# A change to a kernel

A Trainium2 kernel in Tile. Each change is traced through the code before it is run; then its result is given, and at the end why.

## The inputs

From the reference program:

~~~python
D_MODEL = 1024
BATCH = 1
SEQ = 1024
DEPTH = 1
DEC_BATCH = 8
DEC_SEQ = 8
PAST_LEN = 8192
PAGE_SIZE = 128
N_HEADS_A = 4
HEAD_K = 128
HEAD_V = 128
QK_W = N_HEADS_A * HEAD_K
WIDTH_A = N_HEADS_A * HEAD_V
QKV_W = 2 * QK_W + WIDTH_A
CONV_W = 4
CHUNK = 64
POOL_WINDOWS = (2, 4, 8, 16)
N_POOL_GROUPS = 4
POOL_GROUP = 128
WIDTH_B = N_POOL_GROUPS * POOL_GROUP
POOL_HIST = 15
D_FF = 4 * D_MODEL
EPS = 1e-6
IN_SPLITS = (QK_W, QK_W, WIDTH_A, WIDTH_A, N_HEADS_A, N_HEADS_A, WIDTH_B, D_MODEL, D_MODEL)
IN_W = 2 * QK_W + 2 * WIDTH_A + 2 * N_HEADS_A + WIDTH_B + 2 * D_MODEL
kernel_name = 'hybrid_gdn_pool_decoder_step'
_drawn_inputs = setup_inputs
def setup_inputs(seed: int = 0) -> dict:
    key = jax.random.key(seed)
    ks = jax.random.split(key, 24)
    f32 = jnp.float32
    def nrm(k, shape, scale):
        return jax.random.normal(k, shape, f32) * scale
    dt = jnp.exp(jax.random.uniform(ks[8], (DEPTH, N_HEADS_A), f32, math.log(1e-3), math.log(1e-1)))
    return {
        'x_prompt': nrm(ks[0], (BATCH, SEQ, D_MODEL), 1.0),
        'x_sample': nrm(ks[1], (DEC_BATCH, DEC_SEQ, D_MODEL), 1.0),
        'state_conv': nrm(ks[2], (DEPTH, DEC_BATCH, CONV_W - 1, QKV_W), 1.0),
        'state_pool': nrm(ks[3], (DEPTH, DEC_BATCH, POOL_HIST, WIDTH_B), 1.0),
        'state_ssm': nrm(ks[4], (DEPTH, DEC_BATCH, N_HEADS_A, HEAD_K, HEAD_V), 0.5),
        'w_in': nrm(ks[5], (DEPTH, D_MODEL, IN_W), D_MODEL ** -0.5),
        'w_conv': nrm(ks[6], (DEPTH, CONV_W, QKV_W), CONV_W ** -0.5),
        'a_log': jnp.log(jax.random.uniform(ks[7], (DEPTH, N_HEADS_A), f32, 1.0, 16.0)),
        'dt_bias': dt + jnp.log(-jnp.expm1(-dt)),
        'w_onorm': 1.0 + nrm(ks[9], (DEPTH, HEAD_V), 0.02),
        'w_pool_mix': nrm(ks[10], (DEPTH, N_POOL_GROUPS, POOL_GROUP, POOL_GROUP), POOL_GROUP ** -0.5),
        'pool_scale': 1.0 + nrm(ks[11], (DEPTH, WIDTH_B), 0.02),
        'w_a_out': nrm(ks[12], (DEPTH, WIDTH_A, D_MODEL), WIDTH_A ** -0.5),
        'w_b_out': nrm(ks[13], (DEPTH, WIDTH_B, D_MODEL), WIDTH_B ** -0.5),
        'w_o': nrm(ks[14], (DEPTH, D_MODEL, D_MODEL), D_MODEL ** -0.5),
        'g_attn': 1.0 + nrm(ks[15], (DEPTH, D_MODEL), 0.02),
        'g_mlp': 1.0 + nrm(ks[16], (DEPTH, D_MODEL), 0.02),
        'w_up': nrm(ks[17], (DEPTH, D_MODEL, D_FF), D_MODEL ** -0.5),
        'w_down': nrm(ks[18], (DEPTH, D_FF, D_MODEL), D_FF ** -0.5),
        'g_final': 1.0 + nrm(ks[19], (D_MODEL,), 0.02),
    }
def setup_inputs(seed=0):
    import zlib
    import numpy as np
    out = dict(_drawn_inputs(seed))
    spreads = {}
    factors = {'w_onorm': 8.0, 'pool_scale': 6.136, 'g_mlp': 3.396, 'g_final': 2.846}
    for name, (base, spread) in spreads.items():
        noise = np.random.default_rng([zlib.crc32(name.encode()), seed]).standard_normal(out[name].shape)
        drawn = base * np.exp(spread * noise) if base else spread * noise
        out[name] = jnp.asarray(drawn.astype(out[name].dtype))
    for name, factor in factors.items():
        out[name] = (out[name] * factor).astype(out[name].dtype)
    return out
~~~

## The kernel

This version passes the check below. Parts that the changes do not touch are left out, as marked.

~~~python
from collections import deque
from heapq import heappop, heappush
from contextlib import ExitStack
import numpy as np
import concourse.bass as bass
import concourse.tile as tile
from concourse import mybir
F32 = mybir.dt.float32
F32R = mybir.dt.float32r
BF16 = mybir.dt.bfloat16
I32 = mybir.dt.int32
AF = mybir.ActivationFunctionType
# ... lines 13 to 15 left out
P = 128
D = 1024
KD = D // P
NT = 1088
NP = 1024
TBS = [(0, 384), (384, 384), (768, 320)]
# ... lines 22 to 24 left out
EPS = 1e-6
WINS = (2, 4, 8, 16)
HIST = 15
CT, CB = 544, 272
G, ORDER = 8, (0, 3, 2, 1, 4, 5, 6)
MAGIC = 1597463007.0
# ... lines 31 to 35 left out
C_CNT = 1160
C_W = 1186
C_ID = C_W
def constants():
# ... lines 40 to 54 left out
    at = C_CNT
# ... lines 56 to 59 left out
class Builder:
# ... lines 61 to 63 left out
    def name(self, s):
        self.n += 1
        return f"{s}_{self.n}"
    def tr(self, out, in_, k=P):
        self.nc.tensor.transpose(out=out, in_=in_, identity=self.ident[0:k, 0:k])
    def rsqrt(self, x, cols):
        v = self.nc.vector
        y = self.sm.tile([P, cols], F32, name=self.name("rs"), tag=f"rs{cols}", bufs=4)
        t = self.sm.tile([P, cols], F32, name=self.name("rt"), tag=f"rt{cols}", bufs=2)
        v.tensor_scalar(out=y.bitcast(I32), in0=x.bitcast(I32), scalar1=-0.5, scalar2=MAGIC,
                        op0=ALU.mult, op1=ALU.add)
        for _ in range(3):
            v.tensor_mul(t, y, y)
            v.scalar_tensor_tensor(out=t, in0=t, scalar=-0.5, in1=x, op0=ALU.mult, op1=ALU.mult)
            v.scalar_tensor_tensor(out=y, in0=t, scalar=1.5, in1=y, op0=ALU.add, op1=ALU.mult)
        return y
# ... lines 80 to 86 left out
        for _ in range(3):
            v.scalar_tensor_tensor(out=t, in0=y, scalar=z, in1=y, op0=ALU.mult, op1=ALU.mult)
            v.scalar_tensor_tensor(out=y, in0=t, scalar=1.5, in1=y, op0=ALU.add, op1=ALU.mult)
    def load(self, src, kb, pool=None):
# ... lines 91 to 98 left out
    def weights(self, src, kb, hi=None, lo=None, raw=None, pool=None, early=False):
# ... lines 100 to 105 left out
            hi, lo = self.wtile("wh"), self.wtile("wl")
# ... lines 107 to 113 left out
    def wtile(self, tag):
# ... lines 115 to 117 left out
        return self.wp.tile([P, D], F32R, name=self.name(tag), tag=tag, bufs=2)
    def mm3(self, ps, wh, wl, xh, xl, first, last):
        mm = self.nc.tensor.matmul
        mm(ps, lhsT=wh, rhs=xh, start=first, stop=False)
        mm(ps, lhsT=wh, rhs=xl, start=False, stop=False)
        mm(ps, lhsT=wl, rhs=xh, start=False, stop=last)
# ... lines 124 to 129 left out
    def gemm_steps(self, w, sub, x, tb, nk=KD):
        n = TBS[tb][1]
        ps = self.psmm()
# ... lines 133 to 140 left out
    def drain(self, steps):
# ... lines 142 to 146 left out
    def pump(self, pe, side=0):
# ... lines 148 to 163 left out
    def build(self):
        tc, nc = self.tc, self.nc
        with ExitStack() as ctx, ExitStack() as ctx2:
            self.cp = ctx.enter_context(tc.tile_pool(name="cp", bufs=1))
            self.sm = ctx.enter_context(tc.tile_pool(name="sm", bufs=1))
            self.wp = ctx.enter_context(tc.tile_pool(name="wp", bufs=1))
# ... lines 170 to 191 left out
            with tc.tile_pool(name="p0", bufs=1, reuse_waits="tile") as self.p0:
                self.start()
            with tc.tile_pool(name="g", bufs=1, reuse_waits="tile") as self.g:
# ... lines 195 to 201 left out
                for kind in range(3):
                    self.drain(self.conv(0, kind, *self.first[kind][1:], qkv))
# ... lines 204 to 215 left out
            right = lambda nm, to: to.enter_context(tc.tile_pool(name=nm, bufs=1, side="right", reuse_waits="tile"))
            ctxx = ExitStack()
            self.X = right("X", ctxx)
            with tc.tile_pool(name="mx", bufs=1, side="right", reuse_waits="tile") as self.mx:
# ... lines 220 to 229 left out
            with tc.tile_pool(name="pu", bufs=1, space=PSUM, reuse_waits="tile") as self.pu:
# ... lines 231 to 240 left out
    def tmp(self):
        return self.st.tile([P, 544], F32, name=self.name("tmp"), tag="tmp", bufs=5)
    def start(self):
# ... lines 244 to 252 left out
        for t in range(NCH):
            rows = P if t < 8 else 64
            x = self.p0.tile([P, D], F32, name=self.name("x"), tag="x", bufs=9)
            src = a["x_prompt"][0, t * P:(t + 1) * P, :] if t < 8 else a["x_sample"].rearrange("b t d -> (b t) d")
# ... lines 257 to 263 left out
        ps = self.psch()
# ... lines 265 to 270 left out
        self.first = [self.weights(None, KD, raw=raws[0], early=True), self.weights(None, KD, raw=raws[1], early=True),
                      self.weights(None, KD, raw=raws[2], hi=extra[0], lo=extra[1], early=True)]
# ... lines 273 to 290 left out
        ps = self.psch()
# ... lines 292 to 308 left out
        ps = self.psch()
# ... lines 310 to 313 left out
        ps = self.psch()
# ... lines 315 to 325 left out
    def stats1(self, tb):
        nc, ss = self.nc, self.ss
        n = TBS[tb][1]
        tiles = self.tiles1(tb)
        rstd = self.sm.tile([P, 3], F32, name=self.name("rstd"), tag="rs3", bufs=4)
        for j, (t, rows) in enumerate(tiles):
            junk = self.p0.tile([P, D], BF16, name=self.name("junk"), tag="junk", bufs=1)
            nc.scalar.activation(out=junk[0:rows, :], in_=self.xt[t][0:rows, :], func=AF.Square,
                                 accum_out=ss[0:rows, t:t + 1])
            self.rsqrt1(rstd[0:rows, j:j + 1], ss[0:rows, t:t + 1], 1.0 / D, EPS)
        psr = self.psch()
        for j, (t, rows) in enumerate(tiles):
# ... lines 338 to 341 left out
    def norm1(self, tb):
        nc = self.nc
        t0, n = TBS[tb]
        tiles = self.tiles1(tb)
# ... lines 346 to 349 left out
        for k in range(KD):
# ... lines 351 to 359 left out
            if k % 4 == 0:
                xs = self.p0.tile([P, 4, 384], F32, name=self.name("xs"), tag="xs", bufs=2)
# ... lines 362 to 371 left out
    def gates(self):
        nc, a, v = self.nc, self.a, self.nc.vector
        A = self.g.tile([P, 512], F32, name="ga_", tag="o", bufs=2)
        B = self.g.tile([P, 512], F32, name="gb_", tag="o", bufs=2)
# ... lines 376 to 383 left out
        for tb, (t0, n) in enumerate(TBS):
# ... lines 385 to 390 left out
        ps = self.pstr()
        for c in range(NCH):
            rows = P if c < 8 else 64
# ... lines 394 to 431 left out
        ps = self.psch()
# ... lines 433 to 445 left out
        ps = self.psch()
# ... lines 447 to 453 left out
        ps = self.psch()
# ... lines 455 to 459 left out
    def projected(self, m, tag, w):
        R = self.rp.tile([P, 1115], F32, name=self.name("R"), tag=tag, bufs=2)
# ... lines 462 to 465 left out
    def keep(self, state, tb, ps):
        nc = self.nc
        _, R, Rs = state
        t0, n = TBS[tb]
# ... lines 470 to 535 left out
    def prepare(self, h, qkv):
# ... lines 537 to 540 left out
        rows = lambda t, w: t[0:P * 512].rearrange("(p c) -> p c", c=512)[:, 0:w]
# ... lines 542 to 562 left out
        for r, src in zip(out, (qkv[2], qkv[2], qkv[3])):
# ... lines 564 to 575 left out
        for _ in zip(*grow):
            self.pump(600, 600)
        return out
    def gt(self, tag, nb, bufs=2):
# ... lines 580 to 585 left out
        ps = self.pstr()
# ... lines 587 to 591 left out
    def products(self, h, qT, kT, c0, nb):
# ... lines 593 to 599 left out
        sq = self.sm.tile([P, 2, nb], F32, name=self.name("sqk"), tag=f"sqk{nb}", bufs=2)
# ... lines 601 to 608 left out
        def squares(src, which):
            ps = self.pstr()
            for i in range(nb):
                self.tr(bl(ps, i), ch(src, i))
            for i in range(nb):
                junk = g.tile([P, P], BF16, name=self.name("jk"), tag="jk", bufs=1)
                nc.scalar.activation(out=junk, in_=bl(ps, i), func=AF.Square, accum_out=sq[:, which, i:i + 1])
            return ps
        squares(qT, 0)
        ps = squares(kT, 1)
# ... lines 619 to 651 left out
        ps = self.pstr()
# ... lines 653 to 657 left out
        ps = self.pstr()
# ... lines 659 to 664 left out
        ps = self.pstr()
# ... lines 666 to 672 left out
        ps = self.pstr()
# ... lines 674 to 685 left out
        ps = self.pstr()
# ... lines 687 to 691 left out
        ps = self.pstr()
# ... lines 693 to 697 left out
    def chain(self, h, qT, kT, prep):
# ... lines 699 to 703 left out
        S = None
        for r in prep[0:2]:
            c0, nb, kd, vs, qk, U, br2, rq = (r[k] for k in ("c0", "nb", "kd", "vs", "qk", "U", "br2", "rq"))
            o = g.tile([P, 512], F32, name=self.name("o"), tag="o", bufs=2)
            for i in range(nb):
# ... lines 709 to 711 left out
                if c:
# ... lines 713 to 715 left out
                    rt = small("rt")
# ... lines 717 to 719 left out
                    nc.scalar.activation(out=qs, in_=p1[:, P:2 * P], func=AF.Copy, scale=self.eG[:, c, h:h + 1])
                    self.pump(1000, 1200)
                else:
                    rt = vs[:, b]
                p2 = self.psch()
                nc.tensor.matmul(p2[:, 0:P], lhsT=U[:, b], rhs=rt, start=True, stop=True)
# ... lines 726 to 730 left out
                Sn = small("S")
                if c:
                    v.scalar_tensor_tensor(out=Sn, in0=S, scalar=self.eGL[:, c, h:h + 1], in1=p3[:, 0:P],
# ... lines 734 to 736 left out
                S = Sn
# ... lines 738 to 744 left out
            self.side.appendleft(("out", self.normed(h, c0, nb, o, rq)))
        nc.gpsimd.dma_start(out=self.o["ssm_prompt"][0, 0, h], in_=S)
        while any(n == "out" for n, _ in self.side):
            self.pump(2000, 1000)
    def small(self, tag, bufs=2):
# ... lines 750 to 752 left out
    def samples(self, h, qT, kT, r):
# ... lines 754 to 759 left out
        v.tensor_copy(kq[:, :, 0, :], kT[:, NP:NT].rearrange("p (b t) -> p b t", t=8))
        v.tensor_copy(kq[:, :, 1, :], qT[:, NP:NT].rearrange("p (b t) -> p b t", t=8))
        yield 500
        ps = self.pstr()
# ... lines 764 to 775 left out
        for s in range(2):
            self.tr(p1[:, s * P:(s + 1) * P], kqS[:, s, :])
        rt = small("rs", 1)
        v.scalar_tensor_tensor(out=rt, in0=p1[:, 0:P], scalar=self.neG[:, 8, h:h + 1], in1=vs, op0=ALU.mult, op1=ALU.add)
        qs = small("qss", 1)
        nc.scalar.activation(out=qs, in_=p1[:, P:2 * P], func=AF.Copy, scale=self.eG[:, 8, h:h + 1])
        yield 300
        p2 = self.pstr()
        nc.tensor.matmul(p2[:, 0:P], lhsT=U, rhs=rt, start=True, stop=True)
# ... lines 785 to 804 left out
    def normed(self, h, c0, nb, o, rq):
        nc, v, g = self.nc, self.nc.vector, self.g
        so = self.sm.tile([P, nb], F32, name=self.name("so"), tag=f"so{nb}", bufs=2)
        for i in range(nb):
            junk = g.tile([P, P], BF16, name=self.name("jo"), tag="jo", bufs=1)
            nc.scalar.activation(out=junk, in_=o[:, i * P:(i + 1) * P], func=AF.Square, accum_out=so[:, i:i + 1])
        yield 100
        v.scalar_tensor_tensor(out=so, in0=so, scalar=1.0 / P, in1=rq[:, 1, :], op0=ALU.mult, op1=ALU.mult)
        v.tensor_scalar(out=so, in0=so, scalar1=EPS, scalar2=None, op0=ALU.add)
        f = self.rsqrt(so, nb)
# ... lines 815 to 819 left out
        ps = self.pstr()
        for i in range(nb):
            self.tr(ps[:, i * P:(i + 1) * P], o[:, i * P:(i + 1) * P])
        n = 64 if c0 == 8 else nb * P
        t = self.wide([512])
        nc.scalar.activation(out=t[:, 0:n], in_=ps[:, 0:n], func=AF.Copy, scale=self.honorm[:, 0:1])
        nc.sync.dma_start(out=self.on_d[h, :, c0 * P:c0 * P + n], in_=t[:, 0:n])
        yield 100
    def conv_out(self):
        nc = self.nc
        for q in range(3):
            ps = self.pstr()
            for j in range(4):
                self.tr(ps[0:27, j * P:(j + 1) * P], self.tails[:, q * 4 + j, :])
            t = self.g.tile([P, 512], F32, name=self.name("cvo"), tag="ot", bufs=2)
            nc.vector.tensor_copy(t[0:27, :], ps[0:27, :])
            cs = slice(q * 512, (q + 1) * 512)
            nc.gpsimd.dma_start(out=self.o["conv_prompt"][0, 0, :, cs], in_=t[0:3, :])
            nc.gpsimd.dma_start(out=self.o["conv_sample"][0, :, :, cs].rearrange("b t c -> (b t) c"), in_=t[3:27, :])
            yield 600
    def gate(self, dst, col, m):
        nc = self.nc
        w = self.weights(self.w_in(col + m * P), KD)
        for tb, (t0, n) in enumerate(TBS):
            ps = yield from self.gemm_steps(w, 0, self.hT, tb)
            t = self.tmp()
            nc.scalar.activation(out=t[:, 0:n], in_=ps, func=AF.Tanh, scale=0.5)
            if dst is self.tz_d:
                nc.vector.scalar_tensor_tensor(out=t[:, 0:n], in0=t[:, 0:n], scalar=1.0, in1=ps, op0=ALU.add,
                                               op1=ALU.mult)
            nc.sync.dma_start(out=dst[m, :, t0:t0 + n], in_=t[:, 0:n])
    def pool_branch(self):
# ... lines 852 to 858 left out
        def tick():
            nonlocal ticks
            ticks += 1
            if pend and pend[0][0] <= ticks and next(pend[0][1], None) is None:
                pend.popleft()
        for gi, win in reversed(list(enumerate(WINS))):
            cnt = C_CNT + sum(WINS[:gi]) - gi
            w = self.weights(self.w_in(2056 + gi * P), KD)
            A, B = self.big(), self.big()
# ... lines 868 to 871 left out
            for tb, (t0, n) in enumerate(TBS):
                ps = self.gemm(w, 0, self.hT, tb)
                np_ = min(n, NP - t0)
                nc.scalar.copy(out=A[:, HIST + t0:HIST + t0 + np_], in_=ps[:, 0:np_])
# ... lines 876 to 878 left out
            nc.gpsimd.tensor_copy(pt[:, gi, 0:15], A[:, NP:NP + 15])
            nc.gpsimd.tensor_copy(pt[:, gi, 15:79].rearrange("p (b t) -> p b t", t=8), As[:, :, HIST:23])
            L = HIST + NP
            src, srcs, step = A, As, 1
            other, others = B, Bs
            Cc = self.big() if win > 2 else None
            Cs = self.mx.tile([P, 8, 23], F32, name=self.name("Cs"), tag="As", bufs=4) if win > 2 else None
            while step < win:
                lo = 2 * step - 1
                v.tensor_tensor(out=other[:, lo:L], in0=src[:, lo:L], in1=src[:, lo - step:L - step], op=ALU.add)
                v.tensor_tensor(out=others[:, :, lo:23], in0=srcs[:, :, lo:23], in1=srcs[:, :, lo - step:23 - step],
                                op=ALU.add)
                if src is A:
                    src, srcs, other, others = other, others, Cc, Cs
                else:
                    src, srcs, other, others = other, others, src, srcs
                step *= 2
            pl = self.big()
            v.scalar_tensor_tensor(out=pl[:, win - 1:NP], in0=src[:, HIST + win - 1:L], scalar=1.0 / win,
                                   in1=A[:, HIST + win - 1:L], op0=ALU.mult, op1=ALU.subtract)
            v.tensor_tensor(out=pl[:, 0:win - 1], in0=src[:, HIST:HIST + win - 1], in1=C[:, cnt:cnt + win - 1],
                            op=ALU.mult)
            v.tensor_tensor(out=pl[:, 0:win - 1], in0=pl[:, 0:win - 1], in1=A[:, HIST:HIST + win - 1],
                            op=ALU.subtract)
            v.scalar_tensor_tensor(out=pl[:, NP:NT].rearrange("p (b t) -> p b t", t=8), in0=srcs[:, :, HIST:23],
                                   scalar=1.0 / win, in1=As[:, :, HIST:23], op0=ALU.mult, op1=ALU.subtract)
            pend.append((ticks + 3, self.pool_mix(gi, wm, pl)))
# ... lines 906 to 908 left out
        for f in self.rest:
            for i, _ in enumerate(f):
                if i % KD == KD - 1:
# ... lines 912 to 915 left out
        ps = self.psch()
        for gi in range(4):
            self.tr(ps[0:79, gi * P:(gi + 1) * P], pt[:, gi, :])
# ... lines 919 to 922 left out
    def pool_mix(self, gi, wm, pl):
        nc, v = self.nc, self.nc.vector
        hi, lo = self.big(F32R), self.big(F32R)
        for tb, (t0, n) in enumerate(TBS):
            ps = self.psch()
            nc.tensor.matmul(ps[:, 0:n], lhsT=wm[:, gi * P:(gi + 1) * P], rhs=pl[:, t0:t0 + n], start=True, stop=True)
            nc.scalar.activation(out=hi[:, t0:t0 + n], in_=ps[:, 0:n], func=AF.Copy, scale=self.p_scale(gi))
            v.scalar_tensor_tensor(out=lo[:, t0:t0 + n], in0=ps[:, 0:n], scalar=self.p_scale(gi),
                                   in1=hi[:, t0:t0 + n].bitcast(F32), op0=ALU.mult, op1=ALU.subtract)
# ... lines 932 to 934 left out
    def sub(self, tiles):
        return lambda k, tb: tuple(t[:, TBS[tb][0]:TBS[tb][0] + TBS[tb][1]] for t in tiles[k])
    def split(self, hi, lo, f, eng=None):
        self.nc.scalar.copy(out=hi, in_=f)
        (eng or self.nc.vector).tensor_tensor(out=lo, in0=f, in1=hi.bitcast(F32), op=ALU.subtract)
    def gate_z(self, h):
# ... lines 941 to 944 left out
        for tb, (t0, n) in enumerate(TBS):
            on, t = self.tmp(), self.tmp()
            nc.gpsimd.dma_start(out=on[:, 0:n], in_=self.on_d[h, :, t0:t0 + n])
            nc.gpsimd.dma_start(out=t[:, 0:n], in_=self.tz_d[h, :, t0:t0 + n])
            v.tensor_tensor(out=on[:, 0:n], in0=on[:, 0:n], in1=t[:, 0:n], op=ALU.mult)
            self.split(hi[:, t0:t0 + n], lo[:, t0:t0 + n], on[:, 0:n])
        self.oa.append((hi, lo))
    def outs(self):
# ... lines 953 to 955 left out
        for m in range(KD):
            w = self.weights([self.a[k][0, :, m * P:(m + 1) * P] for k in ("w_a_out", "w_b_out")], KD)
            for tb, (t0, n) in enumerate(TBS):
                u = []
                for i, (x, d) in enumerate(((self.oa, self.ta_d), (self.ob, self.tb_d))):
                    wk = [t[:, 4 * i:4 * i + 4, :] for t in w]
                    t = self.tmp()
                    nc.sync.dma_start(out=t[:, 0:n], in_=d[m, :, t0:t0 + n])
                    ps = self.gemm(wk, 0, self.sub(x), tb, 4)
                    v.scalar_tensor_tensor(out=t[:, 0:n], in0=t[:, 0:n], scalar=1.0, in1=ps, op0=ALU.add, op1=ALU.mult)
                    u.append(t)
                v.tensor_tensor(out=u[0][:, 0:n], in0=u[0][:, 0:n], in1=u[1][:, 0:n], op=ALU.add)
                for c in range(2):
                    lo, hi = max(t0, c * CT), min(t0 + n, (c + 1) * CT)
                    if lo < hi:
                        g = self.mg[c][m // 2]
                        at = slice(lo - c * CT, hi - c * CT)
                        self.split(g[0][:, m % 2, at], g[1][:, m % 2, at], u[0][:, lo - t0:hi - t0])
    def place(self, at, dt):
        pool, n = at
        return {"X": self.X, "Y": self.Y}[pool].tile([P, NT], dt, name=self.name("z"), tag=f"z{n}", bufs=1)
    def slot(self, until, dt=F32R):
        at = heappop(self.places)[1]
        heappush(self.places, (until, at))
        return self.place(at, dt)
    def pp(self, tag="b1"):
        return self.pu.tile([P, 2, 512], F32, name=self.name("pp"), tag=tag, bufs={"b1": 2}.get(tag, 1))
    def ppn(self):
        self.npp = getattr(self, "npp", -1) + 1
        return self.pp(("b1", "b2", "b1", "b3")[self.npp % 4])
    def halves(self, t):
        return t.rearrange("p (b t) -> p b t", b=2)
    def project(self, c):
        nc, v = self.nc, self.nc.vector
        ops = [tuple(self.slot(2 * q - 12).rearrange("p (k t) -> p k t", k=4) for _ in range(2)) for q in range(7)]
        self.B.append(ops)
        home = (self.fp, "tq") if c == 0 else (self.st, "acc")
        acc = home[0].tile([P, CT], F32, name=self.name("acc"), tag=home[1], bufs=1)
        cols = slice(c * CT, (c + 1) * CT)
        for i in range(KD):
            kt, j = i // 2, i % 2
            m = kt + 4 * j
# ... lines 998 to 1003 stand in the diff
                    xh, xl = (t[:, k % 2, b * CB:(b + 1) * CB] for t in self.mg[c][k // 2])
                    self.mm3(ps[:, b, 0:CB], w[0][:, k, :], w[1][:, k, :], xh, xl, k == 0, k == KD - 1)
            if c == 1 and i in (1, 4):
                self.norm2(0, self.acc0, i == 4)
            v.scalar_tensor_tensor(out=self.halves(x), in0=ps[:, :, 0:CB], scalar=0.5, in1=self.halves(x),
                                   op0=ALU.mult, op1=ALU.add)
            nc.gpsimd.dma_start(out=self.x1_d[m, :, cols], in_=x)
            if j == 0:
                F = self.fp.tile([P, 7, CB], F32, name=self.name("F"), tag="F", bufs=1)
            nc.scalar.activation(out=F[:, 2 * j:2 * j + 2, :], in_=self.halves(x), func=AF.Copy, scale=self.g_mlp(m))
            if i == 0:
                nc.scalar.activation(out=acc, in_=x, func=AF.Square)
            else:
# ... lines 1017 to 1035 stand in the diff
            self.acc1 = acc
    def norm2(self, c, acc, second):
        nc, v = self.nc, self.nc.vector
        cuts = [(b, j, min(P, CB - j * P)) for b in range(2) for j in range(3)]
        if not second:
            ss = self.sm.tile([P, 6], F32, name=self.name("ss2"), tag="ms6", bufs=2)
            v.memset(ss, 1.0)
            ps = self.pp()[:, 0, :]
            for n, (b, j, rows) in enumerate(cuts):
                nc.tensor.matmul(ps[0:rows, n:n + 1], lhsT=acc[:, b * CB + j * P:b * CB + j * P + rows],
                                 rhs=self.one, start=True, stop=True)
            for n, (b, j, rows) in enumerate(cuts):
                v.tensor_scalar(out=ss[0:rows, n:n + 1], in0=ps[0:rows, n:n + 1], scalar1=1.0 / D, scalar2=EPS,
                                op0=ALU.mult, op1=ALU.add)
            self.rstd2 = self.rsqrt(ss, 6)
            return
        ps = self.pp()
        for n, (b, j, rows) in enumerate(cuts):
            self.tr(ps[:, b, j * P:j * P + rows], self.rstd2[0:rows, n:n + 1].broadcast_to([rows, P]), rows)
        nc.scalar.copy(out=self.halves(self.rb[:, c * CT:(c + 1) * CT]), in_=ps[:, :, 0:CB])
    def a_raw(self, i):
        if not hasattr(self, "raws"):
            self.raws, self.aops, self.ss_ = {}, {}, {}
        if i < 16 and i not in self.raws:
            tag = ("wr", "wl")[i % 2]
            self.raws[i] = [self.wp.tile([P, 4, 256], F32, name=self.name("raw"), tag=tag, bufs=2) for _ in range(2)]
            for j, t in enumerate(self.raws[i]):
                self.nc.sync.dma_start(out=t, in_=self.a["w_up"][0, j * 512:(j + 1) * 512, i * 256:(i + 1) * 256]
                                       .rearrange("(k p) c -> p k c", p=P))
    def a_op(self, i, q):
        if i >= 16:
            return
        nc, v = self.nc, self.nc.vector
# ... lines 1069 to 1077 stand in the diff
        elif q == 4:
# ... lines 1079 to 1085 stand in the diff
        self.aops[i, q] = hi, lo
    def product(self, i, q, ps, c, first):
        ah, al = self.aops[i, q]
        bh, bl = self.B[c][q]
        mm, out = self.nc.tensor.matmul, ps[:, c, 0:CB]
        for k in range(4):
# ... lines 1092 to 1098 stand in the diff
        b1, b2, b3 = (self.pp(t) for t in ("b1", "b2", "b3"))
        c1, c16, c5, c167, h21 = (None,) * 5
        def run(q, ps, first):
            for c in cs:
                self.product(i, q, ps, c, first)
        def copied(ps, t=None):
            t = self.tmp() if t is None else t
            nc.scalar.copy(out=at(t), in_=ps[:, sl, 0:CB])
            return t
        def done(src, t, row, n):
            rb = self.rb.rearrange("p (c n t) -> p n c t", c=2, n=2)[:, n, sl, :]
            v.scalar_tensor_tensor(out=at(t), in0=src, scalar=0.0, in1=rb, op0=ALU.max, op1=ALU.mult)
            nc.scalar.activation(out=at(t), in_=at(t), func=AF.Square)
            if (row, n) != (0, 1):
                keep(t, (0, 1, 5)[row + n])
        def keep(t, q):
            nc.sync.dma_start(out=self.F_d[i, q].rearrange("p (c t) -> p c t", c=2)[:, sl, :], in_=at(t))
        def less(o, a, b, q):
            nc.gpsimd.tensor_tensor(out=at(o), in0=at(a), in1=at(b), op=ALU.subtract)
# ... lines 1118 to 1168 stand in the diff
                self.t += 2
                if q == 0:
                    self.a_raw(i + 2)
# ... lines 1172 to 1177 stand in the diff
    def plan_down(self):
        self.steps = []
        for g in range(G):
            order = [(0, 0), (0, 1), (1, 1), (1, 0)]
            for n, (c, pp) in enumerate(order if g % 2 == 0 else [(1 - c, pp) for c, pp in order]):
                if g and n == 0:
                    self.steps[-1][0].append(g)
                else:
                    self.steps.append(([g], c, pp))
        use, self.until, t = {}, {}, 0
        for gs, c, pp in self.steps:
            for n, q in enumerate(ORDER):
                for j, g in enumerate(gs):
                    for k in (("A", g, pp, q), ("B", g, c, q)):
                        use.setdefault(k, t + n * len(gs) + j)
                        self.until[k] = t + n * len(gs) + j + 1
            t += 7 * len(gs)
        self.end, self.bops, self.ev = t, {}, []
        at = lambda t, f, *args: self.ev.append((t, len(self.ev), f, args))
# ... lines 1197 to 1210 stand in the diff
            at(7 * n - 8, self.x_load, pp, c)
        at(self.end - 40, self.g_load)
        self.ev.sort(key=lambda e: e[:2])
        self.xs, self.ys, self.lows = {}, {}, {}
        self.events(-15)
    def events(self, t):
        while self.ev and self.ev[0][0] <= t:
            _, _, f, args = self.ev.pop(0)
            f(*args)
    def x_load(self, pp, c):
        for i in range(2):
            x = self.xs[pp, i, c] = self.slot(1e6, F32).rearrange("q (p t) -> q p t", p=2)
            for p in range(2):
                self.nc.sync.dma_start(out=x[:, p, :], in_=self.x1_d[4 * pp + 2 * p + i, :, c * CT:(c + 1) * CT])
    def da_raw(self, g, pp):
        tag = ("wr", "wl")[pp]
        r = [self.wp.tile([P, D], F32, name=self.name("raw"), tag=tag, bufs=2) for _ in range(2)]
        for j in range(2):
            src = self.a["w_down"][0, g * 512:(g + 1) * 512, pp * 512:(pp + 1) * 512]
            self.nc.sync.dma_start(out=r[j].rearrange("p (k c) -> p k c", k=2),
                                   in_=src.rearrange("(k j p) c -> j p k c", j=2, p=P)[j])
        self.raws[g, pp, "d"] = [[t.rearrange("p (n i c) -> p i n c", i=2, c=P)[:, i] for t in r] for i in range(2)]
    def da_sum(self, g, pp, q):
        po = self.nc.gpsimd
        (a11, a12), (a21, a22) = self.raws[g, pp, "d"]
        if (g, pp) not in self.ss_:
            if (g, pp) == (0, 0):
                t = self.fp.tile([P, 3, 512], F32, name=self.name("S"), tag="F", bufs=1)
                S = [t[:, n, :] for n in (0, 1, 2, 1)]
            else:
                t, u = (self.slot(9, F32) if g == 0 else
                        self.wp.tile([P, D], F32, name=self.name("S"), tag="wh", bufs=2) for _ in range(2))
                S = [z[:, n * 512:(n + 1) * 512] for z in (t, u) for n in range(2)]
            self.ss_[g, pp] = [s.rearrange("p (n c) -> p n c", c=P) for s in S]
        S = self.ss_[g, pp]
        if q == 3:
            po.tensor_tensor(out=S[0], in0=a21, in1=a22, op=ALU.add)
        elif q == 2:
            po.tensor_tensor(out=S[1], in0=S[0], in1=a11, op=ALU.subtract)
        elif q == 4:
            po.tensor_tensor(out=S[2], in0=a11, in1=a21, op=ALU.subtract)
        elif q == 5:
            po.tensor_tensor(out=S[3], in0=a12, in1=S[1], op=ALU.subtract)
    def da_op(self, g, pp, q):
        (a11, a12), (a21, a22) = self.raws[g, pp, "d"]
        S = self.ss_.get((g, pp), (None,) * 4)
        t = self.slot(self.until["A", g, pp, q])
        hi, lo = (t[:, n * 512:(n + 1) * 512].rearrange("p (n c) -> p n c", c=P) for n in range(2))
        f = (a11, a12, S[1], S[0], S[2], S[3], a22)[q]
        self.nc.scalar.copy(out=hi, in_=f)
        self.lows["A", g, pp, q] = hi, lo, f
        self.aops[g, pp, q] = [t.rearrange("p (k b) c -> p k b c", k=2) for t in (hi, lo)]
    def db_load(self, g, c, q):
        t = self.slot(self.until["B", g, c, q])
        hi, lo = (t[:, n * CT:(n + 1) * CT] for n in range(2))
        self.nc.sync.dma_start(out=lo.bitcast(F32).rearrange("p (k t) -> p k t", k=2),
                               in_=self.F_d[2 * g:2 * g + 2, q, :, c * CB:(c + 1) * CB].rearrange("k p t -> p k t"))
        self.bops[g, c, q] = hi, lo
    def db_op(self, g, c, q):
        hi, lo = self.bops[g, c, q]
        self.nc.scalar.copy(out=hi, in_=lo.bitcast(F32))
        self.lows["B", g, c, q] = hi, lo, lo.bitcast(F32)
# ... lines 1273 to 1281 stand in the diff
                ah, al = self.aops[g, pp, q]
                bh, bl = (t.rearrange("p (k t) -> p k t", k=2) for t in self.bops[g, c, q])
                for p in range(2):
                    for k in range(2):
                        for n, (l, r) in enumerate(((ah, bh), (ah, bl), (al, bh))):
                            nc.tensor.matmul(ps[:, p, 0:CB], lhsT=l[:, k, p, :], rhs=r[:, k, :],
                                             start=first and j + k + n == 0,
                                             stop=j == len(gs) - 1 and k == 1 and n == 2, skip_group_check=not first)
        def copied(ps):
            t = self.halves(self.tmp())
            nc.scalar.copy(out=t, in_=ps[:, :, 0:CB])
            return t
        def add(x, t, eng):
            eng.tensor_tensor(out=x, in0=x, in1=t, op=ALU.add)
        for q in ORDER:
            b = {0: b1, 3: b3, 2: b1, 1: b2, 4: b1, 5: b3, 6: b1}[q]
            run(q, b, q in (0, 1, 3))
            side()
            if q in (0, 2, 4):
                x = xv(*{0: (0, 0), 2: (0, 1), 4: (1, 1)}[q])
                add(x, copied(b), po)
# ... lines 1303 to 1379 stand in the diff
_OUTS = [("y_prompt", (1, 1024, 1024)), ("y_sample", (8, 8, 1024)), ("conv_prompt", (1, 1, 3, 1536)),
         ("pool_prompt", (1, 1, 15, 512)), ("ssm_prompt", (1, 1, 4, 128, 128)), ("conv_sample", (1, 8, 3, 1536)),
         ("pool_sample", (1, 8, 15, 512)), ("ssm_sample", (1, 8, 4, 128, 128))]
def kernel(**inputs):
    import concourse.bacc as bacc
    from concourse.bass_utils import run_bass_kernel_spmd
    nc = bacc.Bacc("TRN2", target_bir_lowering=False, num_devices=1)
    arrays = {f"in_{n}_dram": np.ascontiguousarray(inputs[n]) for n in _INS}
    arrays["in_consts_dram"] = constants()
# ... lines 1389 to 1394 left out
    return tuple(r.results[0][f"out_{n}_dram"] for n, _ in _OUTS)
~~~

## The check

Each version is built for the chip and then run in the instruction-level simulator with its race detector on. The run must end, and the outputs must be finite and agree with the reference within bounds. A version can fail by a data race, a semaphore race, a deadlock, NaN or inf, wrong values, a read of memory that it has not written, or a refusal by the build. The simulator fills memory that was never written with NaN and refuses most reads of bytes that still belong to an earlier tile. Tile gives a tile its slot at its first write; tiles of one tag take their slots in the order in which the code first writes them, while other ready work may be reordered; a deadlock over slots is found when the kernel is built.

## Change 1, to the kernel above

~~~diff
--- before.py
+++ after.py
@@ -998,6 +998,10 @@
             w = self.weights(self.a["w_o"][0, :, m * P:(m + 1) * P], KD)
             x = self.tmp()
             nc.sync.dma_start(out=x, in_=self.xT_d[m, :, cols])
+            if i == KD - 1 and c == 1:
+                self.a_raw(0)
+                for q in range(4):
+                    self.a_op(0, q)
             ps = self.ppn()
             for b in range(2):
                 for k in range(KD):
@@ -1017,19 +1021,17 @@
                 t = self.tmp()
                 nc.scalar.activation(out=t, in_=x, func=AF.Square)
                 nc.gpsimd.tensor_tensor(out=acc, in0=acc, in1=t, op=ALU.add)
-            if j == 1:
-                if i == KD - 1 and c == 1:
-                    self.a_raw(0)
-                    self.a_raw(1)
-                    self.a_op(0, 0)
-                    self.a_op(0, 1)
-                sub = lambda o, a, b: v.tensor_tensor(out=F[:, o, :], in0=F[:, a, :], in1=F[:, b, :], op=ALU.subtract)
+            sub = lambda o, a, b: v.tensor_tensor(out=F[:, o, :], in0=F[:, a, :], in1=F[:, b, :], op=ALU.subtract)
+            if j == 0:
                 sub(4, 1, 0)
+                todo = ((0, 0), (3, 4))
+            else:
                 sub(5, 3, 4)
                 sub(1, 3, 1)
                 sub(6, 2, 5)
-                for q, s in enumerate((0, 2, 5, 4, 1, 3, 6)):
-                    self.split(ops[q][0][:, kt, :], ops[q][1][:, kt, :], F[:, s, :])
+                todo = ((1, 2), (2, 5), (4, 1), (5, 3), (6, 6))
+            for q, s in todo:
+                self.split(ops[q][0][:, kt, :], ops[q][1][:, kt, :], F[:, s, :])
         if c == 0:
             self.acc0 = acc
         else:
@@ -1069,9 +1071,13 @@
         half = lambda t, n: t[:, :, n * P:(n + 1) * P]
         r0, r1 = self.raws[i]
         a11, a21, a12, a22 = half(r0, 0), half(r0, 1), half(r1, 0), half(r1, 1)
-        if q == 2:
-            self.ss_[i] = self.fp.tile([P, 3, 512], F32, name=self.name("S"), tag="F", bufs=1)
-        S = [self.ss_[i][:, n, :].rearrange("p (k c) -> p k c", k=4) for n in range(3)] if q >= 2 else None
+        if q in (2, 4) and i == 0:
+            t = self.wp.tile([P, D], F32, name=self.name("S"), tag="wh", bufs=2)
+            self.ss_.setdefault(i, []).extend(t[:, n * 512:(n + 1) * 512].rearrange("p (k c) -> p k c", k=4) for n in range(2))
+        elif q == 2:
+            t = self.fp.tile([P, 3, 512], F32, name=self.name("S"), tag="F", bufs=1)
+            self.ss_[i] = [t[:, n, :].rearrange("p (k c) -> p k c", k=4) for n in range(3)]
+        S = self.ss_[i] if q >= 2 else None
         if q == 2:
             v.tensor_tensor(out=S[0], in0=a21, in1=a22, op=ALU.add)
             v.tensor_tensor(out=S[1], in0=S[0], in1=a11, op=ALU.subtract)
@@ -1079,7 +1085,7 @@
             v.tensor_tensor(out=S[2], in0=a11, in1=a21, op=ALU.subtract)
         elif q == 5:
             v.tensor_tensor(out=S[1], in0=a12, in1=S[1], op=ALU.subtract)
-        src = (a11, a12, S and S[1], S and S[0], S and S[2], S and S[1], a22)[q]
+        src = {0: a11, 1: a12, 6: a22}[q] if q in (0, 1, 6) else S[{2: 1, 3: 0, 4: 2, 5: 1}[q]]
         t = self.slot(q - 216 if i == 0 else 14 * (i - 16) + 2 * q + 2)
         hi, lo = (t[:, n * 512:(n + 1) * 512].rearrange("p (k c) -> p k c", k=4) for n in range(2))
         self.split(hi, lo, src)
@@ -1092,7 +1098,7 @@
             for n, (l, r) in enumerate(((ah, bh), (ah, bl), (al, bh))):
                 mm(out, lhsT=l[:, k, :], rhs=r[:, k, :], start=first and k + n == 0, stop=k == 3 and n == 2,
                    skip_group_check=not first)
-    def up_pair(self, i, cs, side):
+    def up_pair(self, i, cs, side, late=False):
         nc, v = self.nc, self.nc.vector
         sl = slice(cs[0], cs[-1] + 1)
         at = lambda t: self.halves(t)[:, sl, :]
@@ -1118,51 +1124,62 @@
             keep(o, q)
         def plus(ps, t):
             v.tensor_tensor(out=at(t), in0=at(t), in1=ps, op=ALU.add)
+        before = (lambda q: None) if late else side
+        after = side if late else (lambda q: None)
         run(0, b1, True)
-        side(0)
+        before(0)
         c1 = copied(b1, self.fp.tile([P, CT], F32, name=self.name("tq"), tag="tq", bufs=1))
+        after(0)
         run(1, b2, True)
-        side(1)
+        before(1)
         plus(b2[:, sl, 0:CB], c1)
         done(at(c1), c1, 0, 0)
+        after(1)
         run(2, b1, False)
-        side(2)
+        before(2)
         c16 = copied(b1)
+        after(2)
         run(3, b3, True)
-        side(3)
+        before(3)
         c5 = copied(b3)
+        after(3)
         run(4, b1, False)
-        side(4)
+        before(4)
         c167 = copied(b1)
         plus(at(c167), c5)
         done(at(c5), c5, 1, 1)
+        after(4)
         run(5, b3, False)
-        side(5)
+        before(5)
         plus(b3[:, sl, 0:CB], c16)
         done(at(c16), c16, 0, 1)
         t2, t4 = (self.wp.tile([P, D], F32, name=self.name("t24"), tag="wh", bufs=2)[:, 0:CT] for _ in range(2))
         less(c167, c16, c1, 3)
         less(c16, c5, c16, 4)
         less(t2, c5, c167, 2)
+        after(5)
         run(6, b1, False)
-        side(6)
+        before(6)
         h21 = self.tmp()
         done(b1[:, sl, 0:CB], h21, 1, 0)
         less(t4, h21, t2, 6)
+        after(6)
     def up_all(self):
         def first(q):
             self.t += 1
-            if q + 2 < 7:
-                self.a_op(0, q + 2)
-            if q in (1, 4):
-                self.norm2(1, self.acc1, q == 4)
+            if q == 0:
+                self.a_raw(1)
+            if q < 3:
+                self.a_op(0, q + 4)
+            if q in (3, 5):
+                self.norm2(1, self.acc1, q == 5)
         def second(q):
             self.t += 1
             if q == 0:
                 self.a_raw(2)
             self.a_op(1, q)
         self.t = -224
-        self.up_pair(0, (0,), first)
+        self.up_pair(0, (0,), first, True)
         self.up_pair(0, (1,), second)
         for i in range(1, 16):
             def side(q):
@@ -1172,6 +1189,8 @@
                 self.a_op(i + 1, q)
                 if i == 14 and q == 3:
                     self.plan_down()
+                elif i == 14 and q == 6:
+                    self.events(self.t)
                 elif i == 15:
                     self.events(self.t)
             self.up_pair(i, (0, 1), side)
@@ -1197,14 +1216,15 @@
         for (kind, g, n, q), u in use.items():
             if kind == "B":
                 at(u - 13, self.db_load, g, n, q)
-                at(u - 6, self.db_op, g, n, q)
-                at(u - 5, self.low, "B", g, n, q)
+                e = 4 if (g, n) == (0, 0) else 0
+                at(u - 6 - e, self.db_op, g, n, q)
+                at(u - 5 - e, self.low, "B", g, n, q)
             else:
-                u = 2 * u - 8 if (g, n) == (0, 0) else u
+                u = 2 * u - 5 if (g, n) == (0, 0) else u
                 if q == 0:
                     at(u - 20, self.da_raw, g, n)
                 if 2 <= q < 6:
-                    at(max(u - 10, -12), self.da_sum, g, n, q)
+                    at(max(u - 10, -14), self.da_sum, g, n, q)
                 at(u - 6, self.da_op, g, n, q)
                 at(u - 5, self.low, "A", g, n, q)
         for n, (pp, c) in enumerate(((0, 0), (1, 0), (1, 1), (0, 1))):
@@ -1273,9 +1293,9 @@
     def low(self, *k):
         hi, lo, f = self.lows.pop(k)
         self.nc.vector.tensor_tensor(out=lo, in0=f, in1=hi.bitcast(F32), op=ALU.subtract)
-    def down_step(self, gs, c, pp, side):
+    def down_step(self, gs, c, pp, banks, side):
         nc, v, po = self.nc, self.nc.vector, self.nc.gpsimd
-        b1, b2, b3 = (self.pp(t) for t in ("b1", "b2", "b3"))
+        b1, b2, b3 = banks
         xv = lambda i, n: self.xs[pp, i, c][:, :, n * CB:(n + 1) * CB]
         def run(q, ps, first):
             for j, g in enumerate(gs):
@@ -1303,77 +1323,113 @@
             else:
                 add(xv(*{3: (1, 1), 1: (0, 0), 5: (0, 1), 6: (1, 0)}[q]), b[:, :, 0:CB], v)
     def down_all(self):
-        todo = []
         for n, (gs, c, pp) in enumerate(self.steps):
+            left = len(self.steps) - n
+            if left == 3:
+                self.outputs(c)
+                banks = [self.pp("b1"), self.pp("b1"), self.pp("b2")]
+                self.spare = [banks[1][:, h, :] for h in range(2)]
+            elif left == 2:
+                self.outputs(c)
+            pos = iter(range(7))
             def side():
                 self.t += len(gs)
                 self.events(self.t)
-                if todo:
-                    todo.pop(0)()
-            self.down_step(gs, c, pp, side)
-            if n == len(self.steps) - 3:
-                self.outputs(c)
-                todo.extend(lambda j=j, c=c: self.last_tile(c, j, (0, 1)) for j in range(5))
-                todo.append(lambda c=c: self.last_rstd(c))
-            elif n == len(self.steps) - 2:
-                self.outputs(c)
-                todo.extend(lambda j=j, c=c: (self.last_tile(c, j, (1,)), self.last_out(1 - c, j)) for j in range(5))
-        for f in todo:
-            f()
-        for j in range(5):
-            self.last_tile(c, j, (0,))
-        self.last_rstd(c)
-        for j in range(5):
-            self.last_out(c, j)
+                if left <= 3:
+                    self.last_side(left, next(pos))
+            if left > 3:
+                b = [self.pp(t) for t in ("b1", "b2", "b3")]
+            else:
+                b = [banks[0], banks[2], self.pp("b3")] if left == 3 else (
+                    [banks[2], self.pp("b1"), self.pp("b3")] if left == 2 else [b[1], self.pp("b2"), self.pp("b3")])
+            self.down_step(gs, c, pp, b, side)
+        rest = [self.pp("b2"), self.pp("b3")]
+        c = 0
+        bank = {3: self.spare[0], 4: self.spare[1], 0: rest[0][:, 0, :], 1: rest[0][:, 1, :], 2: rest[1][:, 0, :]}
+        for j in (3, 4, 0, 1, 2):
+            self.turned(c, j, 0, bank[j])
+        for j in (3, 4, 0, 1, 2):
+            self.squares(c, j, 0, bank[j], j in (4, 1))
+        for j in (3, 4):
+            self.times_g(c, j, 0, bank[j])
+        for n in range(4):
+            self.last_rstd(c, n)
+        for j in (3, 0, 1, 2, 4):
+            self.last_out(c, j, bank.get(j) if j < 3 else None, j == 4)
+    def last_side(self, left, pos):
+        if pos < 5:
+            c, s = {3: (1, 0), 2: (1, 1), 1: (0, 1)}[left]
+            bank = self.spare[pos % 2]
+            self.turned(c, pos, s, bank)
+            self.squares(c, pos, s, bank, False)
+            self.times_g(c, pos, s, bank)
+        elif left == 2:
+            self.last_rstd(1, 2 * pos - 10)
+            self.last_rstd(1, 2 * pos - 9)
+        if left == 1:
+            if pos < 5:
+                self.last_out(1, pos, None, pos % 2 == 1)
+            elif pos == 5:
+                self.last_rstd(0, -1)
     def g_load(self):
         self.gf = self.slot(1e6, F32)[:, 0:D]
         self.nc.gpsimd.dma_start(out=self.gf, in_=self.a["g_final"].unsqueeze(0).broadcast_to([P, D]))
     def outputs(self, c):
         sq = self.sm.tile([P, 2, 6], F32, name=self.name("sqf"), tag="sqf", bufs=2)
         self.nc.vector.memset(sq, 0.5)
-        self.ys[c] = sq, [self.slot(1e6, F32)[:, 0:D] for _ in range(5)], {}
-    def last_tile(self, c, j, halves):
+        self.ys[c] = sq, {}
+    def rows(self, j):
+        return min(P, CT - j * P)
+    def turned(self, c, j, s, bank):
+        for m in range(4):
+            self.tr(bank[0:self.rows(j), m * P:(m + 1) * P],
+                    self.xs[s, m % 2, c][:, m // 2, j * P:j * P + self.rows(j)])
+    def squares(self, c, j, s, bank, dve):
+        ps, sq = bank[0:self.rows(j), :], self.ys[c][0][0:self.rows(j), s, j:j + 1]
+        junk = self.tmp()[0:self.rows(j), 0:512]
+        self.nc.scalar.activation(out=junk, in_=ps, func=AF.Square, accum_out=sq)
+    def times_g(self, c, j, s, bank):
+        r, half = self.rows(j), slice(s * 512, (s + 1) * 512)
+        if j not in self.ys[c][1]:
+            self.ys[c][1][j] = self.slot(1e6, F32)[:, 0:D]
+        self.nc.vector.tensor_tensor(out=self.ys[c][1][j][0:r, half], in0=bank[0:r, :], in1=self.gf[0:r, half], op=ALU.mult)
+    def last_rstd(self, c, n):
+        v, sq = self.nc.vector, self.ys[c][0]
+        if n == -1:
+            v.tensor_scalar(out=sq[:, 1, :], in0=sq[:, 1, :], scalar1=1.0 / D, scalar2=EPS, op0=ALU.mult, op1=ALU.add)
+            return
+        if n == 0:
+            if c == 1:
+                self.last_rstd(c, -1)
+            x, y, t = (self.sm.tile([P, 6], F32, name=self.name(g), tag=g + "6", bufs=b)
+                       for g, b in (("ms", 2), ("rs", 4), ("rt", 2)))
+            v.scalar_tensor_tensor(out=x, in0=sq[:, 0, :], scalar=1.0 / D, in1=sq[:, 1, :], op0=ALU.mult, op1=ALU.add)
+            v.tensor_scalar(out=y.bitcast(I32), in0=x.bitcast(I32), scalar1=-0.5, scalar2=MAGIC, op0=ALU.mult, op1=ALU.add)
+            self.ys[c, "rstd"] = x, y, t
+            return
+        x, y, t = self.ys[c, "rstd"]
+        v.tensor_mul(t, y, y)
+        v.scalar_tensor_tensor(out=t, in0=t, scalar=-0.5, in1=x, op0=ALU.mult, op1=ALU.mult)
+        v.scalar_tensor_tensor(out=y, in0=t, scalar=1.5, in1=y, op0=ALU.add, op1=ALU.mult)
+    def last_out(self, c, j, bank, dve):
         nc, v = self.nc, self.nc.vector
-        sq, y, held = self.ys[c]
-        rows = min(P, CT - j * P)
-        if len(halves) == 2 or j % 2 == 0:
-            self.pair = self.pp() if halves != (0,) or j != 2 else self.pp("b2")
-        for s in halves:
-            ps = self.pair[0:rows, s if len(halves) == 2 else j % 2, :]
-            for m in range(4):
-                self.tr(ps[:, m * P:(m + 1) * P], self.xs[s, m % 2, c][:, m // 2, j * P:j * P + rows])
-        for s in halves:
-            ps = self.pair[0:rows, s if len(halves) == 2 else j % 2, :]
-            junk = self.tmp()[0:rows, 0:512]
-            nc.scalar.activation(out=junk, in_=ps, func=AF.Square, accum_out=sq[0:rows, s, j:j + 1])
-            half = slice(s * 512, (s + 1) * 512)
-            if halves == (0,):
-                held[j] = ps
-            else:
-                v.tensor_tensor(out=y[j][0:rows, half], in0=ps, in1=self.gf[0:rows, half], op=ALU.mult)
-    def last_rstd(self, c):
-        v, sq = self.nc.vector, self.ys[c][0]
-        x = self.sm.tile([P, 6], F32, name=self.name("msf"), tag="ms6", bufs=2)
-        v.tensor_tensor(out=x, in0=sq[:, 0, :], in1=sq[:, 1, :], op=ALU.add)
-        v.tensor_scalar(out=x, in0=x, scalar1=1.0 / D, scalar2=EPS, op0=ALU.mult, op1=ALU.add)
-        self.ys[c, "rstd"] = self.rsqrt(x, 6)
-    def last_out(self, c, j):
-        nc, v = self.nc, self.nc.vector
-        _, ys, held = self.ys[c]
-        rows = min(P, CT - j * P)
-        y, rstd = ys[j][0:rows, :], self.ys[c, "rstd"][0:rows, j:j + 1]
-        todo = slice(512, D) if held else slice(0, D)
-        nc.scalar.activation(out=y[:, todo], in_=y[:, todo], func=AF.Copy, scale=rstd)
-        if held:
-            v.scalar_tensor_tensor(out=y[:, 0:512], in0=held[j], scalar=rstd, in1=self.gf[0:rows, 0:512],
+        r = self.rows(j)
+        y, rstd = self.ys[c][1][j][0:r, :], self.ys[c, "rstd"][1][0:r, j:j + 1]
+        at = slice(512, D) if bank is not None else slice(0, D)
+        if dve:
+            v.tensor_scalar(out=y[:, at], in0=y[:, at], scalar1=rstd, scalar2=None, op0=ALU.mult)
+        else:
+            nc.scalar.activation(out=y[:, at], in_=y[:, at], func=AF.Copy, scale=rstd)
+        if bank is not None:
+            v.scalar_tensor_tensor(out=y[:, 0:512], in0=bank[0:r, :], scalar=rstd, in1=self.gf[0:r, 0:512],
                                    op0=ALU.mult, op1=ALU.mult)
         t0 = c * CT + j * P
-        n = max(0, min(rows, NP - t0))
+        n = max(0, min(r, NP - t0))
         if n:
             nc.sync.dma_start(out=self.o["y_prompt"][0, t0:t0 + n, :], in_=y[0:n, :])
-        if n < rows:
-            nc.sync.dma_start(out=self.o["y_sample"].rearrange("b t d -> (b t) d")[t0 + n - NP:t0 + rows - NP, :],
-                              in_=y[n:rows, :])
+        if n < r:
+            nc.sync.dma_start(out=self.o["y_sample"].rearrange("b t d -> (b t) d")[t0 + n - NP:t0 + r - NP, :],
+                              in_=y[n:r, :])
 _INS = ["x_prompt", "x_sample", "state_conv", "state_pool", "state_ssm", "w_in", "w_conv", "a_log", "dt_bias",
         "w_onorm", "w_pool_mix", "pool_scale", "w_a_out", "w_b_out", "w_o", "g_attn", "g_mlp", "w_up", "w_down",
         "g_final"]
~~~

### Trace

1. Hunks in order.
 - `project`: `a_raw(0)` and `a_op(0, 0..3)` move ahead of the last matmuls (tags `wr`, `wh`, places `z{n}`).
 - `project`: the `F` splits are spread over `j == 0` and `j == 1`.
 - `a_op`: for `i == 0` the sums `S` live in two `wh` tiles rather than `F`; `src` becomes a lookup.
 - `up_pair`: `late` swaps the side call to after the drains.
 - `up_all`: `a_raw(1)`, `a_op(0, 4..6)` and `norm2(1, ...)` shift; `i == 14, q == 6` runs events.
 - `plan_down`: new times for A(0,0) and B(0,0).
 - `down_step`/`down_all`: PSUM tiles passed in, a `spare` b1 tile held for the last three steps.
 - Tail: `last_side`, `turned`, `squares`, `times_g`, `last_rstd`, `last_out` replace `last_tile` and its companions.

2. `F` spread. At `j == 0`, F[0:2] is written and `sub(4, 1, 0)` makes F4; `((0, 0), (3, 4))` copies F0 and F4. At `j == 1`, F[2:4] arrives, F5 = F3-F4, F1 = F3-F1, F6 = F2-F5, and the rest follow. The map is q0:F0, q1:F2, q2:F5, q3:F4, q4:F1, q5:F3, q6:F6, equal to the removed `(0, 2, 5, 4, 1, 3, 6)`. F1 is read by `sub(4, 1, 0)` before it is overwritten. Closed.

3. Could `a_op(0, 0..3)` ahead of the i = 7 matmuls deadlock? S (`wh`, bufs=2) is first written after the `wh` tile of i = 7, so it needs only i = 6's slot, whose matmuls are earlier. `a_raw(0)` comes after that iteration's weights. A place could still hold an `mg[1]` tile (the heap's initial contents are left out). Then the a_op write waits on the i = 7 matmuls, but those need only `w`, `mg` and a bank, none produced by a_op. No cycle is visible. The order of `slot` calls (ops, then a_op(0,0) to a_op(0,6), then a_op(1,q)) is unchanged, so the places given out are the same ones.

4. `a_op` names. At i = 0, q = 2 the list gets S[0], S[1]; at q = 4 it grows to four, and S[2] is the first half of the second tile. q = 3 reads S[0], q = 5 rewrites and reads S[1]. For i > 0 the list has three views. Every index exists when it is read. The second `wh` tile waits for i = 7's weights, already issued. `t2, t4` take `wh` after run 5; the S tiles are last read in a_op(0,5) and a_op(0,4), which are emitted after runs 1 and 0. Closed.

5. `late` first pair: run(q) needs `aops[0, q]`. q = 0..3 exist from `project`; `after(0..2)` makes 4..6 before run(4). `raws[1]` is loaded in `after(0)`, before `second` uses it. `norm2(1, ...)` at q = 3 and 5 asks for `pp()` (tag b1, two slots): the pair holds one, norm2 uses the other, twice in turn. Its `rb` columns are c = 1, first read by `up_pair(0, (1,), ...)`, emitted later. Closed.

6. Event times. `self.t` is -210 after i = 0, -14 after i = 14, 0 after i = 15. B(0,0,n): load n-13, op n-10, low n-9; ordered, all before use at n. A(0,0), u = 2n-5:
 - raw -25, run inside `plan_down`.
 - q0 op -11; q3 sum -13, op -9.
 - q2 sum -11, op -7, low -6.
 - q4 sum -7, op -3; q5 sum -5, op -1, low 0.
 - q6 op 1, low 2, use at 6.
 Is S[1] overwritten too soon (S[3] is the same view at (0,0))? low of q2 at -6 precedes the q5 sum at -5. The sum tile takes `F` at t = -12, after a_op(15,5) in i = 14. Closed.

7. Does `da_raw(1, 0)` take `wr` before A(0,0,6) is read? A(1,0,0) is first used at 21+1 = 22, so the raw load is at 2, the same time as low of A(0,0,6). Ties sort by insertion; A(0,0,...) enters `use` first, so low is emitted first. `da_raw(0, 1)` at -13 runs in i = 15, after a_op(15,6) has read `wl`. Closed.

8. Places at the up/down seam. Each q of i = 15 frees four B places and one A place (until -12+2q). Demand at -12 is two, by -10 five, by -8 ten; freed are five, ten, fifteen. The A operands moved later, which eases this.

9. Last steps: ([6,7],1,0), ([7],1,1), ([7],0,1), ([7],0,0). At left = 3, the side turns xs[0,·,1], complete; left = 2 turns xs[1,·,1]; left = 1 turns xs[0-column s=1], complete. The tail does (0,0). `outputs(1)` and `outputs(0)` set `sq` before its use. Each step calls `side` seven times, matching `range(7)`.

10. PSUM. b1 has two slots, b2 and b3 one each, two banks apiece: eight banks. Left 3: b1 tile, b2 tile, b3, with spare the other b1, first written after run 0, in allocation order. Left 2: roles (old b2, new b1, new b3); new b1 takes the slot of `banks[0]`, finished in left 3. Left 1: `b[1]` is that b1 tile, plus new b2 after `banks[2]` is done. Tail: new b2 and b3. Each reused tile begins its new role with q = 0, `start` true, in each bank p; the Trainium skill says that this clears the bits over the bank and quadrants, so old sums do not leak. No tile waits on one used later.

11. Bank sharing in `spare`: PE transposes, then ACT squares and DVE `times_g` read the same bank. The Trainium skill warns that even two readers of one bank collide; Tile serializes two engines on one bank of a tile, so these are ordered. Each DVE op has one PSUM input (`bank`) and one SBUF (`gf`), which is legal. All 512 columns over `rows(j)` partitions are written by four transposes before the read.

12. `y` places are now taken lazily. Let s be the start of the merged step. At s+14 live: A(7,0), A(7,1), B(7,0), B(7,1) = 28, xs 8, gf 1: 37, a level reached before the change too. In left 3 each side has just ended one B(7,1) use, and takes at most one y, so the level does not rise. Left 1's five follow the end of A(7,1). Closed.

13. `last_rstd`: for c = 1, n = 0 first scales sq[1] by 1/D and adds EPS, then x = sq[0]/D + sq[1]; n = 1..3 are three Newton rounds. For c = 0 the scaling is at left 1, pos 5, after all five s = 1 squares; the tail skips it. `rs6`, `rt6`, `ms6` match tags in use with the same shape. Unwritten parts of sq are 0.5 from the memset.

14. `last_out`. c = 1 at left 1: both halves done by `times_g`, rstd done at left 2, pos 6. c = 0: j = 3, 4 scale all 1024 columns after `times_g`; j = 0..2 scale 512:1024 and build 0:512 from bank, rstd and gf. Rows for j = 4 are 32. Nothing unwritten is stored.

15. No fault found. The riskiest new access is the spare b1 tile held across three steps while roles rotate; the lists built for `left == 3`, `2`, `1` close it. The residual doubt is the initial heap of places and the tags inside `load` and `wtile`, which are left out. The forecast is a pass.

Verdict before the run: it passes the check (chance of passing: 83 in 100).

### Result

The version passed the check.

## Why change 1 passed

A near version deadlocked:

~~~text
DeadlockException: Deadlock detected!
Tile S_1571_9072 (needed by I-9172, InstTensorTensor from kernel.py::1087) is waiting for a slot of tag 'wl' of pool 'wp' (bufs=2); all of that tag's slots are held by raw_1580_9168, raw_1581_9169.
If the tiles on a line above must be live at the same time, raise bufs= for their tag or give some of them another tag.
  line 1448, in kernel: with tile.TileContext(nc) as tc:
~~~

From that version to this one:

~~~diff
--- before.py
+++ after.py
@@ -1072,12 +1072,10 @@
         r0, r1 = self.raws[i]
         a11, a21, a12, a22 = half(r0, 0), half(r0, 1), half(r1, 0), half(r1, 1)
-        if q == 2:
-            if i == 0:
-                t, u = (self.wp.tile([P, D], F32, name=self.name("S"), tag=g, bufs=2) for g in ("wh", "wl"))
-                S = [t[:, 0:512], t[:, 512:1024], u[:, 0:512]]
-            else:
-                t = self.fp.tile([P, 3, 512], F32, name=self.name("S"), tag="F", bufs=1)
-                S = [t[:, n, :] for n in range(3)]
-            self.ss_[i] = [t.rearrange("p (k c) -> p k c", k=4) for t in S]
+        if q in (2, 4) and i == 0:
+            t = self.wp.tile([P, D], F32, name=self.name("S"), tag="wh", bufs=2)
+            self.ss_.setdefault(i, []).extend(t[:, n * 512:(n + 1) * 512].rearrange("p (k c) -> p k c", k=4) for n in range(2))
+        elif q == 2:
+            t = self.fp.tile([P, 3, 512], F32, name=self.name("S"), tag="F", bufs=1)
+            self.ss_[i] = [t[:, n, :].rearrange("p (k c) -> p k c", k=4) for n in range(3)]
         S = self.ss_[i] if q >= 2 else None
         if q == 2:
@@ -1088,5 +1086,5 @@
         elif q == 5:
             v.tensor_tensor(out=S[1], in0=a12, in1=S[1], op=ALU.subtract)
-        src = (a11, a12, S and S[1], S and S[0], S and S[2], S and S[1], a22)[q]
+        src = {0: a11, 1: a12, 6: a22}[q] if q in (0, 1, 6) else S[{2: 1, 3: 0, 4: 2, 5: 1}[q]]
         t = self.slot(q - 216 if i == 0 else 14 * (i - 16) + 2 * q + 2)
         hi, lo = (t[:, n * 512:(n + 1) * 512].rearrange("p (k c) -> p k c", k=4) for n in range(2))
@@ -1380,5 +1378,5 @@
         sq = self.sm.tile([P, 2, 6], F32, name=self.name("sqf"), tag="sqf", bufs=2)
         self.nc.vector.memset(sq, 0.5)
-        self.ys[c] = sq, [self.slot(1e6, F32)[:, 0:D] for _ in range(5)]
+        self.ys[c] = sq, {}
     def rows(self, j):
         return min(P, CT - j * P)
@@ -1393,4 +1391,6 @@
     def times_g(self, c, j, s, bank):
         r, half = self.rows(j), slice(s * 512, (s + 1) * 512)
+        if j not in self.ys[c][1]:
+            self.ys[c][1][j] = self.slot(1e6, F32)[:, 0:D]
         self.nc.vector.tensor_tensor(out=self.ys[c][1][j][0:r, half], in0=bank[0:r, :], in1=self.gf[0:r, half], op=ALU.mult)
     def last_rstd(self, c, n):
~~~

The risky place is the storage of the `i == 0` sums. `S[2]` is first written only at q = 4, in `first(0)`, where `self.a_raw(1)` has already run and loaded two tiles of tag `wl`, the whole of its bufs=2.

The near version took `t, u` from `("wh", "wl")` at q = 2, but `u` held only `S[2]`. Tile gives a slot at the first write (a stated rule of the check), so the `tile()` call reserved nothing. The message shows it: `S_1571_9072` needs a `wl` slot at I-9172, held by `raw_1580_9168` and `raw_1581_9169`. The line it names is the one just above `elif q == 5:`, the `S[2]` subtract. The two raws are read last by `a_op(1, 4)` and `a_op(1, 6)`, in `second`, while `run(4, b1, False)` of the first pair already needs `aops[0, 4]`. What exactly holds back those readers is not printed; engine queue order is likely.

Here `if q in (2, 4) and i == 0:` takes the second tile from `wh`. Its two slots then pass from the weights of i = 6 and i = 7 to the two S tiles. The next takers, `t2, t4`, come after run 5, when `a_op(0, 4)` and `a_op(0, 5)` have been issued.

On a chip. No chip run of this version is shown, and a pass in the simulator leaves that open.

The trace in hindsight. The forecast was right. Step 4 decided it: the second `wh` tile waits only for weights already issued, and the S tiles are last read before `t2, t4`. It did not mention that `a_raw(1)` fills `wl` just before `S[2]` is written, the hazard the near run shows. Step 15 ranked the spare b1 tile as riskiest; the near message points at S instead.

Recounting the event times, the sum of 37, the eight banks and the Newton rounds gives the same values.

Steps 3, 8 and 12 rest partly on the left-out initial heap of places, and step 3 also on the partly left-out `weights` and `wtile`. The pass settles the place and tag doubts for this build.

To carry over. When scratch moves to a tag shared with prefetched loads, place each tile's first write, not its `tile()` call, in the order of that tag's first writes, and check that the slots' holders can be released without it.
